# A change to a kernel

A Trainium2 kernel in Tile. Each change is traced through the code before it is run; then its result is given, and at the end why.

## The inputs

From the reference program:

~~~python
D_MODEL = 1024
BATCH = 1
SEQ = 1024
DEPTH = 1
DEC_BATCH = 8
DEC_SEQ = 1
PAST_LEN = 4096
PAGE_SIZE = 128
GDN_HEADS = 8
GDN_DK = 128
GDN_DV = 128
GDN_CONV = 4
GDN_CHUNK = 64
GDN_QK = GDN_HEADS * GDN_DK
GDN_V = GDN_HEADS * GDN_DV
GDN_CONV_CH = 2 * GDN_QK + GDN_V
SWA_Q_HEADS = 16
SWA_KV_HEADS = 4
SWA_GROUP = SWA_Q_HEADS // SWA_KV_HEADS
SWA_HD = 64
SWA_Q = SWA_Q_HEADS * SWA_HD
SWA_KV = SWA_KV_HEADS * SWA_HD
WINDOW = 128
D_FF = 2816
FFN_CONV = 3
IN_WIDTHS = (GDN_CONV_CH, GDN_V, GDN_HEADS, GDN_HEADS, SWA_Q, SWA_KV, SWA_KV, D_MODEL, D_MODEL)
IN_WIDTH = GDN_CONV_CH + GDN_V + 2 * GDN_HEADS + SWA_Q + 2 * SWA_KV + 2 * D_MODEL
EPS = 1e-6
kernel_name = "hybrid_gdn_swa_convffn_adaln_step"
_drawn_inputs = setup_inputs
def setup_inputs(seed: int = 0) -> dict:
    key = jax.random.key(seed)
    ks = jax.random.split(key, 32)
    f32 = jnp.float32
    D = D_MODEL
    def nrm(k, shape, s=1.0):
        return jax.random.normal(k, shape, f32) * s
    dt = jnp.exp(jax.random.uniform(ks[12], (DEPTH, GDN_HEADS), f32, math.log(1e-3), math.log(1e-1)))
    return {
        'x_prompt': nrm(ks[0], (BATCH, SEQ, D)),
        'x_sample': nrm(ks[1], (DEC_BATCH, DEC_SEQ, D)),
        'c_prompt': nrm(ks[2], (BATCH, D)),
        'c_sample': nrm(ks[3], (DEC_BATCH, D)),
        'state_gdn_S': nrm(ks[4], (DEPTH, DEC_BATCH, GDN_HEADS, GDN_DK, GDN_DV), 0.1),
        'state_gdn_conv': nrm(ks[5], (DEPTH, DEC_BATCH, GDN_CONV - 1, GDN_CONV_CH)),
        'cache_swa_k': nrm(ks[6], (DEPTH, DEC_BATCH, WINDOW, SWA_KV_HEADS, SWA_HD)),
        'cache_swa_v': nrm(ks[7], (DEPTH, DEC_BATCH, WINDOW, SWA_KV_HEADS, SWA_HD)),
        'state_ffn_conv': nrm(ks[8], (DEPTH, DEC_BATCH, FFN_CONV - 1, D_FF)),
        'w_mod': nrm(ks[9], (DEPTH, D, 6 * D), 0.5 * D ** -0.5),
        'b_mod': nrm(ks[10], (DEPTH, 6 * D), 0.02),
        'norm1_w': 1.0 + nrm(ks[11], (DEPTH, D), 0.05),
        'norm2_w': 1.0 + nrm(ks[13], (DEPTH, D), 0.05),
        'w_in': nrm(ks[14], (DEPTH, D, IN_WIDTH), D ** -0.5),
        'gdn_conv_w': nrm(ks[15], (DEPTH, GDN_CONV, GDN_CONV_CH), GDN_CONV ** -0.5),
        'gdn_a_log': jnp.log(jax.random.uniform(ks[16], (DEPTH, GDN_HEADS), f32, 1.0, 16.0)),
        'gdn_dt_bias': dt + jnp.log(-jnp.expm1(-dt)),
        'gdn_onorm_w': 1.0 + nrm(ks[17], (DEPTH, GDN_DV), 0.05),
        'w_gdn_out': nrm(ks[18], (DEPTH, GDN_V, D), GDN_V ** -0.5),
        'swa_sinks': nrm(ks[19], (DEPTH, SWA_Q_HEADS)),
        'w_swa_out': nrm(ks[20], (DEPTH, SWA_Q, D), SWA_Q ** -0.5),
        'w_o': nrm(ks[21], (DEPTH, D, D), D ** -0.5),
        'w_ffn_gate': nrm(ks[22], (DEPTH, D, D_FF), D ** -0.5),
        'w_ffn_up': nrm(ks[23], (DEPTH, D, D_FF), D ** -0.5),
        'ffn_conv_w': nrm(ks[24], (DEPTH, FFN_CONV, D_FF), FFN_CONV ** -0.5),
        'ffn_conv_b': nrm(ks[25], (DEPTH, D_FF), 0.02),
        'w_ffn_down': nrm(ks[26], (DEPTH, D_FF, D), D_FF ** -0.5),
        'final_norm_w': 1.0 + nrm(ks[27], (D,), 0.05),
    }
def setup_inputs(seed=0):
    import zlib
    import numpy as np
    out = dict(_drawn_inputs(seed))
    spreads = {}
    factors = {'gdn_onorm_w': 8.0, 'swa_sinks': 8.0, 'ffn_conv_b': 8.0}
    for name, (base, spread) in spreads.items():
        noise = np.random.default_rng([zlib.crc32(name.encode()), seed]).standard_normal(out[name].shape)
        drawn = base * np.exp(spread * noise) if base else spread * noise
        out[name] = __import__('jax').numpy.asarray(drawn.astype(out[name].dtype))
    for name, factor in factors.items():
        out[name] = (out[name] * factor).astype(out[name].dtype)
    return out
~~~

## The kernel

This version passes the check below. Parts that the changes do not touch are left out, as marked.

~~~python
from contextlib import ExitStack, nullcontext
from itertools import chain, islice
import concourse.bass as bass
import concourse.tile as tile
from concourse import mybir
from concourse.masks import make_identity
from concourse._compat import with_exitstack
F32 = mybir.dt.float32
F32R = mybir.dt.float32r
U32 = mybir.dt.uint32
AF = mybir.ActivationFunctionType
ALU = mybir.AluOpType
# ... lines 13 to 15 left out
P = 128
NP = 1024
NS = 8
NT = NP + NS
KC = 8
H = 8
NCH = 8
FT = 22
# ... lines 24 to 27 left out
QUARTERS = [(0, 256), (256, 256), (512, 260), (772, 260)]
HALF = [(0, 512), (512, 520)]
QW = 260
KEPT = {"ident", "ones", "mhalf", "phalf", "vecs", "fcw", "mT", "a2"}
COL_GATE, COL_BETA, COL_SQ = 3072, 4096, 4112
COL_SK, COL_SV, COL_GA, COL_GB = 5136, 5392, 5648, 6672
# ... lines 34 to 49 left out
class Step:
    def __init__(self, ctx, tc, I, O):
        self.ctx, self.tc, self.nc, self.I, self.O = ctx, tc, tc.nc, I, O
        self.cp = self.pool("cp", 1)
        self.dr = self.pool("dr", 1, DRAM)
        self.wctx, self.bctx = ExitStack(), ExitStack()
        self.b1 = self.pool("b1", 1, ctx=self.bctx, side="right")
        self.cp2 = self.pool("cp2", 1, ctx=self.wctx)
        self.where = self.pool("wp", 1, ctx=self.wctx), 2, 1
        self.pmm = self.pool("pmm", 2, PSUM)
        self.pmf = self.pool("pmf", 1, PSUM)
        self.mm, self.turn = [self.pmm], 0
        self.n, self.bufs = 0, {}
        self.lo_engine = None
        self.filler, self.ahead, self.fill_psum = iter(()), False, self.pmf
        self.steps, self.at, self.every = [], 0, 1
    def pool(self, name, bufs, space=None, ctx=None, side=None):
        kw = {} if space is None else {"space": space}
        if side:
            kw["side"] = side
        if space != DRAM:
            kw["reuse_waits"] = "tile"
        return (ctx or self.ctx).enter_context(self.tc.tile_pool(name=name, bufs=bufs, **kw))
    def t(self, pool, shape, tag, dt=F32, bufs=None):
        self.n += 1
        bufs = self.bufs.setdefault((id(pool), tag), bufs)
        kw = {} if bufs is None else {"bufs": bufs}
        return pool.tile(shape, dt, tag=tag, name=f"{tag}_{self.n}", **kw)
# ... lines 78 to 104 left out
    def split(self, hi, lo, x, eng=None):
        self.nc.scalar.activation(hi, x, AF.Copy)
        (eng or self.nc.vector).tensor_tensor(lo, x, hi.bitcast(F32), op=ALU.subtract)
    def load_split(self, pool, shape, src, tags, bufs, raws, home=None):
        raw = self.t(pool, shape, "raw", bufs=raws)
        self.w_load = self.nc.sync.dma_start(raw, src)
        hi, lo = (self.t(home or pool, shape, tag, F32R, bufs=None if home else bufs) for tag in tags)
        self.split(hi, lo, raw, self.lo_engine)
        return hi, lo
    def load_w(self, src, width=P, where=None, tags=("wh", "wl"), home=None):
        pool, bufs, raws = where or self.where
# ... lines 116 to 119 left out
        for _ in self.project_steps(*args, **kw):
# ... lines 121 to 140 left out
    def next_mm(self):
        self.turn = (self.turn + 1) % len(self.mm)
        return self.mm[self.turn]
    def mm3(self, ps, whi, wlo, xhi, xlo, first, last, **kw):
        mm = self.nc.tensor.matmul
        mm(ps, whi, xhi, start=first, stop=False, **kw)
        mm(ps, whi, xlo, start=False, stop=False, **kw)
        self.last_mm = mm(ps, wlo, xhi, start=False, stop=last, **kw).ins
# ... lines 149 to 151 left out
    def transpose(self, out, in_):
        p = in_.shape[0]
        self.nc.tensor.transpose(out, in_, self.ident[:p, :p])
    def vectors(self, pool, psum):
        nc, I = self.nc, self.I
        rows = self.t(pool, [P, 2, P], "pc")
# ... lines 158 to 166 left out
        ps = self.t(psum, [P, 512], "pt")
# ... lines 168 to 180 left out
        nc, I = self.nc, self.I
# ... lines 182 to 188 left out
        ps = self.t(psum, [P, KC, 9], "pt")
# ... lines 190 to 201 left out
        for lo in range(16, 48, 4):
# ... lines 203 to 205 left out
    def modulation(self, pool, psum, ptag, lo, tags, rtag):
        nc = self.nc
        ps = self.t(psum, [P, 512], ptag)
        w = self.I["w_mod"][0][:, lo * P:(lo + 4) * P].rearrange("(k p) c -> p k c", p=P)
        for k0 in range(0, KC, 4):
            ws = []
# ... lines 212 to 218 left out
        rows = self.t(pool, [P, 512], rtag)
        nc.vector.tensor_copy(rows, ps)
        ps = self.t(psum, [P, 4, 9], ptag)
# ... lines 222 to 241 left out
        lo, n = PARTS[t]
# ... lines 243 to 249 left out
    def modulate_part(self, pool, psum, t, xs, a, sh):
        nc = self.nc
        hi, lo = self.h[t]
# ... lines 253 to 273 left out
    def decays(self, pool, psum):
        nc, I = self.nc, self.I
        pool_, bufs, raws = self.where
# ... lines 277 to 281 left out
        for t, (lo, n) in enumerate(PARTS):
# ... lines 283 to 293 left out
        raw = self.t(pool, [P, 9, 16], "ko", bufs=1)
# ... lines 295 to 330 left out
        ps = self.t(self.pmf, [P, 512], "mm")
# ... lines 332 to 345 left out
        rows = self.t(pool, [64, 256], "ko", bufs=1)
# ... lines 347 to 358 left out
        nc, I = self.nc, self.I
# ... lines 360 to 370 left out
        self.first = self.first_head(pool)
# ... lines 372 to 378 left out
        mm, self.mm = self.mm, [self.pmm, self.pmm, self.pmf]
# ... lines 380 to 382 left out
        self.mm = mm
# ... lines 384 to 409 left out
        for _ in self.first:
# ... lines 411 to 415 left out
            self.conv_tile(pool, tile_, out, "raw")
# ... lines 417 to 436 left out
    def key_pair(self, pool, i, kx):
        nc = self.nc
        KH = [self.t(pool, [P, NP], "kh", F32R, bufs=2) for _ in range(2)]
        KL = [self.t(pool, [P, NP], "kl", F32R, bufs=2) for _ in range(2)]
        def k_out(t, ps):
            lo, n = PARTS[t]
            np_ = min(n, NP - lo)
            for s in range(2):
                a, b = slice(s * 64, s * 64 + 64), slice(64 - s * 64, 128 - s * 64)
                src = ps[a, :np_]
                hi = KH[s][a, lo:lo + np_]
# ... lines 448 to 458 left out
    def query_pair(self, pool, qt):
        nc = self.nc
        Qp = [self.t(pool, [P, NP], "qst", F32R, bufs=8) for _ in range(2)]
        def q_out(t, ps):
            lo, n = PARTS[t]
            np_ = min(n, NP - lo)
            for r in range(2):
                a, b = slice(r * 64, r * 64 + 64), slice(64 - r * 64, 128 - r * 64)
                hi = Qp[r][a, lo:lo + np_]
# ... lines 468 to 508 left out
        lo = max(0, n - 1) * P
# ... lines 510 to 555 left out
    def sample_cache(self, pool, psum, kx, vx):
        nc, I = self.nc, self.I
# ... lines 558 to 581 left out
        for hq in range(16):
            p, r, g = hq // 8, hq % 8, hq // 4
            src = self.qs[(hq % 2) * 64:(hq % 2) * 64 + 64, hq // 2, :]
            nc.vector.tensor_copy(qa[(g % 2) * 64:(g % 2) * 64 + 64, p, :, r], src)
        self.samples = kv, qa
    def sample_softmax(self, pool, psum):
        nc, I = self.nc, self.I
# ... lines 589 to 601 left out
        ps = self.t(self.pmf, [P, P], "mm")
# ... lines 603 to 605 left out
        for p in range(2):
            src = I["swa_sinks"][0][p * 8:p * 8 + 8].rearrange("(r o) -> r o", o=1)
# ... lines 608 to 614 left out
        nc.scalar.activation(pr, ps, AF.Exp, bias=sk[:, 3:4], accum_out=sk[:, 4:5])
# ... lines 616 to 618 left out
        ps = self.t(self.pmf, [P, P], "mm")
# ... lines 620 to 691 left out
        for _ in range(n):
# ... lines 693 to 695 left out
    def turn_rows(self, pool):
        nc, I = self.nc, self.I
        self.xT = self.t(self.dr, [KC, P, NT], "xT")
        def load(c):
            x = self.t(pool, [P, NP], "raw")
            w = min(P, NT - c)
            src = I["x_prompt"][0][c:c + P, :] if w == P else I["x_sample"].rearrange("b s d -> (b s) d")
            nc.sync.dma_start(x[:w], src)
            return x
        chunks = range(0, NT, P)
# ... lines 706 to 731 left out
    def delta_prepare(self, pool, psum, h):
        nc = self.nc
        K, Q, V = self.kqv[h]
        G = self.t(pool, [P, NCH, P], "G", bufs=1)
        rows = self.drow[h * NCH:(h + 1) * NCH]
# ... lines 737 to 743 left out
        for a, src in ((0, K), (1, Q)):
# ... lines 745 to 762 left out
        A = self.t(pool, [P, NCH, P], "A", bufs=2)
# ... lines 764 to 786 left out
    def delta_scan(self, pool, psum, h, prep):
        nc, sg = self.nc, self.sg
        (K, Qd, _), W = self.kqv[h], self.W
        _, kd, A, vn, n2, c1 = prep
        S = None
        self.steps, self.at, self.every = [], 0, 2
        def step(ins):
            if h + 2 >= H:
                self.steps.append(ins.ins)
# ... lines 796 to 924 left out
    def conv_states(self, pool, psum):
        nc, I = self.nc, self.I
# ... lines 927 to 929 left out
        for c0 in range(0, 24, 8):
            rows = self.t(pool, [24, NP], "vch")
# ... lines 932 to 953 left out
    def sample_delta(self):
        nc, I = self.nc, self.I
# ... lines 956 to 977 left out
        ps = self.t(self.psm, [P, 1], "mm")
# ... lines 979 to 997 left out
        rows = small(H, P, r=1)[:2 * NS]
        for h0 in (0, 4):
# ... lines 1000 to 1003 left out
            nc.scalar.copy(rows[:, h0:h0 + 4, :], ps)
            yield
        pks = self.t(self.psm, [P, H, NS, 2], "mm")
        for h in range(H):
            self.transpose(pks[:, h].rearrange("p b a -> p (b a)"), rows[:, h, :])
        yield
        pk, dl, o = small(H, NS, 2), small(H, NS), small(H, NS)
        nc.vector.tensor_tensor(pk, pks, bc(eg, 3, 2), op=ALU.mult)
        nc.vector.tensor_scalar_mul(dl, v, 0.5)
        nc.vector.tensor_tensor(dl, dl, pk[:, :, :, 0], op=ALU.subtract)
        nc.vector.tensor_tensor(dl, dl, beta, op=ALU.mult)
        yield
        ps = self.t(self.psm, [H * NS, P], "mm")
# ... lines 1017 to 1019 left out
        dlr = self.t(self.dr, [H, NS, P], "dlr")
# ... lines 1021 to 1023 left out
        nc.vector.tensor_tensor(o, o, pk[:, :, :, 1], op=ALU.add)
        nc.vector.tensor_tensor(pr, o, o, op=ALU.mult)
        yield
        ps = self.t(self.psm, [H * NS, 1], "mm")
# ... lines 1028 to 1033 left out
        nc.sync.dma_start(self.oa[:, :, NP:NT].rearrange("i p b -> p i b"), o)
        for h in range(H):
            if h % 4 == 0:
                yield
            db = self.t(self.b1, [P, KC, 384], "b1l0", F32R).bitcast(F32).rearrange("p k n -> p (k n)") if h == 0 else db
# ... lines 1039 to 1053 left out
    def rows_spread(self, dg, n):
        out = self.t(self.psm, [P, n], "mm")
        self.nc.tensor.matmul(out, self.ones[:n, :], dg[:n, :n], start=True, stop=True)
        return out
    def load_part(self, pool, src, t):
        lo, n = PARTS[t]
        hi = self.t(pool, [P, KC, n], f"b2h{t}", F32R, bufs=1)
        lw = self.t(pool, [P, KC, n], f"b2l{t}", F32R, bufs=1)
        raw = lw.bitcast(F32)
        for k in range(0, KC, 2):
            self.nc.sync.dma_start(raw[:, k:k + 2], src[k:k + 2, :, lo:lo + n].rearrange("k p n -> p k n"))
            self.split(hi[:, k:k + 2], lw[:, k:k + 2], raw[:, k:k + 2])
        return hi, lw
    def sigmoid(self, out, ps, th):
        self.nc.scalar.activation(th, ps, AF.Tanh, scale=0.5)
        self.nc.vector.tensor_scalar(out, th, 0.5, 0.5, op0=ALU.mult, op1=ALU.add)
    def weave(self, *streams):
        tc = self.tc
        p = end = tc.cur_priority
        for gen, start, step in streams:
            at = tc.cur_priority = p + start
            for _ in gen:
                if start < 10000:
                    end = max(end, tc.cur_priority)
                at += step
                tc.cur_priority = max(at, tc.cur_priority) if step == 1 else at
# ... lines 1080 to 1082 left out
    def later(self, f, by=1000000):
# ... lines 1084 to 1088 left out
    def gates(self):
        nc = self.nc
        self.sgb, self.sga = self.t(self.dr, [8, P, NT], "sgb"), self.t(self.dr, [8, P, NT], "sga")
        tiles = [(col + j * P, dst[j]) for col, dst in ((COL_GB, self.sgb), (COL_GA, self.sga)) for j in range(8)]
        load = lambda i: self.win(tiles[i][0], where=self.fill_where[i % len(self.fill_where)])
        ahead = None
        for i, (col, dst) in enumerate(tiles):
            w, ahead = ahead or load(i), None
            def out(t, ps):
                lo, n = PARTS[t]
                s = self.t(self.gt[0], [P, 384], self.gt[1], bufs={"gt": 2, "sgx": 3}.get(self.gt[1]))[:, :n]
                nc.scalar.activation(s, ps, AF.Tanh, scale=0.5)
                nc.gpsimd.tensor_scalar(s, s, 0.5, 0.5, op0=ALU.mult, op1=ALU.add)
                nc.sync.dma_start(dst[:, lo:lo + n], s)
            for t in range(3):
                for step in self.project_steps(w, self.h, out, (t,), self.fill_psum):
                    if self.ahead and ahead is None and i < 15:
                        ahead = load(i + 1)
                    yield
    def branches(self, pool, pool2):
        nc, I = self.nc, self.I
        ob = [self.load_part(pool2, self.ob, t) for t in range(3)]
        ub = [self.t(pool, [P, KC, n], f"t{t}", bufs=1) for t, (_, n) in enumerate(PARTS)]
        self.fill_where, self.gt, self.ahead, self.fill_psum = [self.where], (pool, "sgx"), True, None
        for _ in self.filler:
            pass
        samples = self.sample_delta()
        gate = lambda src, j, t: self.gate_part(pool, src[j][:, PARTS[t][0]:PARTS[t][0] + PARTS[t][1]], t)
        def yb_out(t, ps):
            nc.vector.tensor_tensor(ub[t][:, j, :], ps, gate(self.sgb, j, t), op=ALU.mult)
        def ya_out(t, ps):
# ... lines 1120 to 1123 left out
            for q, (lo, m) in enumerate(QUARTERS):
                c, e = max(lo, r0), min(lo + m, r0 + n)
                if c < e:
                    self.split(*(x[:, j, c - lo:e - lo] for x in self.mix[q]), u[:, c - r0:e - r0])
        for j in range(6):
            w = self.load_w(I["w_swa_out"][0][:, j * P:(j + 1) * P])
            for t in range(3):
                if j or t == 2:
                    with self.tc.issue_after(self.last_mm):
                        next(samples, None)
                self.project(w, ob, yb_out, (t,))
        w = [self.load_w(I["w_swa_out"][0][:, j * P:(j + 1) * P]) for j in (6, 7)]
        for _ in samples:
            pass
        oa = {}
        for t in range(3):
            for j in (6, 7):
                self.project(w[j - 6], ob, yb_out, (t,))
            oa[t] = self.load_part(pool2, self.oa, t)
        self.bctx.close()
        self.bm = self.pool("bm", 1, side="right")
        self.mix = [tuple(self.t(self.bm, [P, KC, QW], f"bm{x}{q}", F32R)[:, :, :n] for x in "hl")
                    for q, (_, n) in enumerate(QUARTERS)]
# ... lines 1147 to 1155 left out
    def gate_part(self, pool, src, t):
        s = self.t(pool, [P, 384], "sgx", bufs=3)[:, :PARTS[t][1]]
        self.nc.sync.dma_start(s, src)
        return s
    def pair_tiles(self, p):
        tags = ("bmh2", "bml2", "pk2", "pk3", "pk4", "pk5", "bmh3") if p else \
            ("bmh0", "bml0", "bmh1", "bml1", "pk6", "pk0", "pk1")
        return [self.room(tag, [P, KC, QW]) for tag in tags]
    def room(self, tag, shape):
        pool = self.bm if tag[0] == "b" else self.pk if int(tag[2]) < 4 else self.pk2
        return self.t(pool, shape, tag, F32R)
    def output_pass(self, pool, q):
        nc = self.nc
        lo, n = QUARTERS[q]
        x1 = self.x1[q // 2][:, :, lo - HALF[q // 2][0]:][:, :, :n]
        def add(t, ps):
            self.add_gated(t, ps, j, 16)
            sq = self.t(pool, [P, QW], "nsq" if j else "nss", bufs=2)[:, :n]
            if q == 3 and j > 4:
                nc.vector.tensor_tensor(sq, x1[:, j, :], x1[:, j, :], op=ALU.mult)
            else:
                nc.scalar.activation(sq, x1[:, j, :], AF.Square)
            if j == 0:
                self.squares[q] = [sq]
            elif j < 6:
                s = self.squares[q][0]
                nc.vector.tensor_tensor(s, s, sq, op=ALU.add)
            else:
                self.squares[q].append(sq)
        for j in range(8):
            if q == 0:
                self.wo.append(self.output_weights(j))
            nc.sync.dma_start(x1[:, j, :], self.xT[j][:, lo:lo + n])
            if q or j:
                self.project(self.wo[j], self.mix, add, parts=(q,), cols=QUARTERS)
            else:
                ps = self.t(self.next_mm(), [P, 512], "mm")[:, :n]
                (wh, wl), (xh, xl) = self.wo[0], self.mix[0]
                for i in range(3 * KC):
                    w, x, k = (wh, (xh, xl)[i % 2], i // 2) if i < 2 * KC else (wl, xh, i - 2 * KC)
                    nc.tensor.matmul(ps, w[:, k, :], x[:, k, :], start=i == 0, stop=i == 3 * KC - 1)
                add(0, ps)
            nc.sync.dma_start(self.x1d[j][:, lo:lo + n], x1[:, j, :])
            yield
    def output_weights(self, j):
        src = self.I["w_o"][0][:, j * P:(j + 1) * P]
        raw = self.t(self.pw, [P, NP], "raw", bufs=3)
        self.nc.sync.dma_start(raw.rearrange("p (k c) -> p k c", k=KC), src.rearrange("(k p) c -> p k c", p=P))
        if j in (0, 2):
            w = [self.t(self.pw, [P, NP], tag, F32R, bufs=1) for tag in (f"w{j}", f"w{j + 1}")]
        else:
            room = self.room(("pk0", "", "pk1", "pk2", "pk3", "pk4", "pk5")[j - 1], [P, KC * QW])
            w = room[:, :NP], room[:, NP:2 * NP]
        for c in (0, 512) if j == 0 else (slice(None),):
            c = c if j else slice(c, c + 512)
            self.split(*(x[:, c] for x in w), raw[:, c])
        return [x.rearrange("p (k c) -> p k c", k=KC) for x in w]
    def x1_cols(self, j, c, n):
        if len(self.x1) == 2:
            return self.x1[c // 512][:, j, c % 512:c % 512 + n]
        return self.x1[j][:, c:c + n]
    def add_gated(self, t, ps, j, m):
        nc = self.nc
        lo, n = QUARTERS[t]
        np_ = min(n, NP - lo)
        x = self.x1_cols(j, lo, n)
        nc.vector.scalar_tensor_tensor(x[:, :np_], ps[:, :np_], self.mT[:, m + j, 8:9], x[:, :np_],
                                       op0=ALU.mult, op1=ALU.add)
        if np_ < n:
            tmp = self.t(self.cp, [P, NS], "gtmp", bufs=2)
            nc.vector.tensor_tensor(tmp, ps[:, np_:n], self.mT[:, m + j, 0:8], op=ALU.mult)
            nc.vector.tensor_tensor(x[:, np_:n], x[:, np_:n], tmp, op=ALU.add)
    def second_norm(self, pool, psum, t):
        nc = self.nc
        sh = self.mT[:, 24:32, :]
        lo, n = QUARTERS[t]
        np_ = min(n, NP - lo)
        p = t // 2
        x = self.x1[p][:, :, lo - HALF[p][0]:][:, :, :n]
# ... lines 1235 to 1237 left out
        r = self.t(psum, [P, 512], "nr", bufs=1)
        ss = r[:, 384:388]
        sqs = self.squares[t]
        for c in range(nc_):
            w = min(P, n - c * P)
            for i, sq in enumerate(sqs):
# ... lines 1244 to 1253 left out
        self.norm_at.append(nc.tensor.matmul(r[:, :n], self.ones, dg.rearrange("p c i -> p (c i)")[:, :n],
                                             start=True, stop=True))
        yield
        for k0 in (0, 4):
            xk = x[:, k0:k0 + 4, :]
            nc.vector.tensor_tensor(xk, xk, bc(r[:, :n], 1, 4), op=ALU.mult)
            if np_ < n:
                xs = xk[:, :, np_:]
                nc.vector.tensor_tensor(xs, xs, self.a2[:, k0:k0 + 4, 0:8], op=ALU.mult)
                nc.vector.tensor_tensor(xs, xs, sh[:, k0:k0 + 4, 0:8], op=ALU.add)
            for k in range(4):
                nc.scalar.activation(xk[:, k, :np_], xk[:, k, :np_], AF.Identity, scale=self.a2[:, k0 + k, 8:9],
                                     bias=sh[:, k0 + k, 8:9])
            yield
    def operands(self, pool, p, stage):
        n = QUARTERS[2 * p][1]
        x1 = self.x1[p]
        a1, a2, b1, b2 = (x1[:, k:k + 4, c:c + n] for c in (0, n) for k in (0, 4))
# ... lines 1272 to 1274 left out
        if stage == 0:
            self.split(*ops[0], a1)
            yield
            self.split(*ops[1], a2)
            yield
            return
        d = self.t(pool, [P, 4, QW], "td", bufs=1)[:, :, :n]
        minus = lambda out, x, y: self.nc.vector.tensor_tensor(out, x, y, op=ALU.subtract)
        minus(a1, b1, a1)
        self.split(*ops[3], a1)
        yield
        minus(d, b2, a1)
        self.split(*ops[2], d)
        yield
        minus(b1, b2, b1)
        self.split(*ops[4], b1)
        yield
        minus(a2, a2, d)
        self.split(*ops[5], a2)
        yield
        self.split(*ops[6], b2)
        yield
    def ffn_states(self, pool, psum):
        nc, I = self.nc, self.I
        fcw = self.fcw
        src = I["state_ffn_conv"][0].rearrange("b j c -> (b j) c")
# ... lines 1301 to 1303 left out
        for c0 in range(0, FT, KC):
            m = min(KC, FT - c0)
            rows = self.t(self.pw, [16, NP], "raw", bufs=3)
            nc.sync.dma_start(rows[:, :m * P], src[:, c0 * P:(c0 + m) * P])
            tp = self.t(psum, [P, KC, 16], "wv", bufs=2)
            for c in range(m):
                self.transpose(tp[:, c, :], rows[:, c * P:(c + 1) * P])
# ... lines 1311 to 1318 left out
    def pair_weights(self, pool, w, f, eng=None):
        raw = []
        for k in (0, 512):
            raw.append(self.t(self.pw, [P, 4, 2 * P], "raw", bufs=3))
            self.nc.sync.dma_start(raw[-1], w[k:k + 512, f * P:(f + 2) * P].rearrange("(k p) c -> p k c", p=P))
        (a0, a1), (b0, b1) = ((r[:, :, :P], r[:, :, P:]) for r in raw)
        n = [0]
        def calc(x, y, op):
            s = self.t(self.pw, [P, 4, P], "ws", bufs=3)
            (eng or self.nc.gpsimd).tensor_tensor(s, x, y, op=op)
            return s
        def put(x):
            t = self.t(self.pw if n[0] < 4 else pool, [P, 2, 4, P], f"w{n[0]}", F32R, bufs=1)
            n[0] += 1
            self.split(t[:, 0], t[:, 1], x)
            return t[:, 0], t[:, 1]
        out = [put(a0), put(b0)]
        s1 = calc(a1, b1, ALU.add)
        s2 = calc(s1, a0, ALU.subtract)
        out += [put(s2), put(s1)]
        s3 = calc(a0, a1, ALU.subtract)
        s4 = calc(b0, s2, ALU.subtract)
        return out + [put(s3), put(b1), put(s4)]
    def pair_product(self, psum, w, pairs, evac, after={}):
        nc = self.nc
        bank = lambda pl, tag, n: self.t(pl, [P, 512], tag, bufs=2)[:, :n]
        width = [QUARTERS[2 * p][1] for p in range(2)]
        x, v, y, r = {}, {}, {}, {}
        def product(ps, p, i, first=True):
            (wh, wl), (xh, xl) = w[i], self.X[p][i]
            kw = {} if first else {"skip_group_check": True}
            with self.tc.issue_after(after[i].ins) if i in after else nullcontext():
                for k in range(4):
                    self.mm3(ps, wh[:, k, :], wl[:, k, :], xh[:, k, :], xl[:, k, :], first and k == 0, k == 3, **kw)
        def keep(p, i):
            self.turn = (self.turn + 1) % KC
            r[p, i] = self.copies[:, self.turn, :width[p]]
            nc.scalar.copy(r[p, i], x[p])
        for p in pairs:
            x[p] = bank(self.pmm, "mm", width[p])
            product(x[p], p, 0)
            keep(p, 0)
        for p in pairs:
            y[p] = bank(psum, "wy", width[p])
# ... lines 1363 to 1367 left out
        for p in pairs:
            v[p] = bank(psum, "wv", width[p])
# ... lines 1370 to 1380 left out
    def ffn_gate_up(self, pool, pool2, psum, f, w, first):
        nc, I = self.nc, self.I
        fcw = self.fcw
        z = [self.t(pool, [P, NT + 2], "fz", bufs=2) for _ in range(2)]
        for i in range(2):
            nc.gpsimd.memset(z[i][:, 0:2], 0.0)
        a = [self.act_tile(pool2) for _ in range(2)]
        done = {}
        def gate(p, i, q, ps, r):
            lo, n = QUARTERS[2 * p + q]
            zq = z[i][:, 2 + lo:2 + lo + n]
            if r is None:
# ... lines 1393 to 1395 left out
            done[p, i] = done.get((p, i), 0) + 1
            if done[p, i] == 2:
                conv(p, i)
        def conv(p, i):
            c, n = HALF[p]
# ... lines 1401 to 1403 left out
            nc.vector.tensor_scalar(ai[:, c:e], zi[:, 2 + c:2 + e], col(2), col(3), op0=ALU.mult, op1=ALU.add)
            for j in (0, 1):
                nc.vector.scalar_tensor_tensor(ai[:, c:e], zi[:, j + c:j + e], col(j), ai[:, c:e],
                                               op0=ALU.mult, op1=ALU.add)
            if p:
                nc.gpsimd.tensor_copy(self.fzl[:, f + i, :], zi[:, NP:NP + 10])
                nc.vector.scalar_tensor_tensor(ai[:, NP:], zi[:, 2 + NP:], col(2), self.fsp[:, f + i, :],
                                               op0=ALU.mult, op1=ALU.add)
# ... lines 1412 to 1417 stand in the diff
        self.pair_product(psum, w, (1,) if first else (0, 1), gate)
        w = self.pair_weights(pool, I["w_ffn_up"][0], f, nc.vector if first else None)
        def up(p, i, q, ps, r):
            lo, n = QUARTERS[2 * p + q]
            aq = a[i][:, lo:lo + n]
            if r is not None:
                nc.vector.tensor_tensor(r, ps, r, op=ALU.add)
# ... lines 1425 to 1488 stand in the diff
            m = min(4, FT - c0)
            tp = self.t(psum, [10, 4, P], "wv", bufs=2)
            for c in range(m):
                self.transpose(tp[:, c, :], self.fzl[:, c0 + c, :])
            zr = self.t(self.pw, [10, 4 * P], "ws", bufs=3)
            nc.vector.tensor_copy(zr[:, :m * P], tp[:, :m].rearrange("r c i -> r (c i)"))
            nc.sync.dma_start(self.O[10][0, 0][:, c0 * P:(c0 + m) * P], zr[0:2, :m * P])
            nc.sync.dma_start(self.O[11][0][:, 1, c0 * P:(c0 + m) * P], zr[2:10, :m * P])
    def norm_rows(self, pool, psum, chunks):
        nc, I = self.nc, self.I
        if not self.fw:
            self.fw = self.t(pool, [P, NP], "fw", bufs=1)
            nc.sync.dma_start(self.fw, I["final_norm_w"].unsqueeze(0).broadcast_to([P, NP]))
        m, w = len(chunks), min(P, NT - chunks[0])
        ss = self.t(pool, [P, 6, 2], "yss", bufs=2)[:w]
        tiles, ys = [], [self.t(self.pw, [P, NP], "raw", bufs=3)[:w] for _ in chunks]
        squares = {3: (0, 0), 6: (4, 1), 7: (7, 2)} if m > 1 else {3: (0, 0), 7: (4, 1)}
        for j in range(8):
# ... lines 1507 to 1513 stand in the diff
                    sq = self.t(self.pw, [P, 4, P], "ws", bufs=3)[:w, :j + 1 - a]
                    nc.scalar.activation(sq, ps[:, a % 4:j % 4 + 1, :], AF.Square, accum_out=ss[:, i, n:n + 1])
            if j == 6 and m > 1:
# ... lines 1517 to 1523 stand in the diff
            nc.vector.scalar_tensor_tensor(ss[:, 3, :], ss[:, 2, :], 1.0 / NP, ss[:, 0, :], op0=ALU.mult, op1=ALU.add)
        else:
            nc.vector.tensor_tensor(ss[:, 2, :1], ss[:, 0, :1], ss[:, 1, :1], op=ALU.add)
            nc.vector.tensor_scalar(ss[:, 3, :1], ss[:, 2, :1], 1.0 / NP, EPS, op0=ALU.mult, op1=ALU.add)
        self.power(ss[:, 4, :m], ss[:, 3, :m], self.mhalf)
        for n, (c, y) in enumerate(zip(chunks, ys)):
# ... lines 1530 to 1536 stand in the diff
                else:
                    nc.vector.scalar_tensor_tensor(y[:, s], tiles[q][n].rearrange("p k i -> p (k i)"), r,
                                                   self.fw[:w, s], op0=ALU.mult, op1=ALU.mult)
                    if m > 1:
                        nc.sync.dma_start(dst[:, s], y[:, s])
            if m == 1:
                nc.sync.dma_start(dst, y)
        yield
    def second_half(self):
        nc, S = self.nc, ExitStack
        with S() as c:
            self.pk, self.pw, self.pk2 = (self.pool(name, 1, ctx=c) for name in ("pk", "pw", "pk2"))
            self.where = self.pw, 1, 3
# ... lines 1550 to 1556 stand in the diff
                    xl = self.pool("xl", 1, ctx=left)
                    self.x1 = [self.t(pl, [P, KC, n], "x1") for pl, (_, n) in zip((xl, xr), HALF)]
                    self.x1d = self.t(self.dr, [KC, P, NT], "x1d")
                    self.squares, self.X, self.wo = {}, {}, []
                    norm = lambda q: self.second_norm(xr, psum, q)
                    self.weave((chain(*(self.output_pass(xr, q) for q in range(4))), 0, 1),
                               (self.ffn_states(xr, psum), 300, 30),
                               (chain(norm(0), self.operands(xr, 0, 0)), 250, 10),
                               (chain(norm(1), self.operands(xr, 0, 1)), 490, 20),
                               (chain(norm(2), self.operands(xr, 1, 0)), 730, 120))
                with S() as left:
                    pool = self.pool("pf", 1, ctx=left)
                    w = self.pair_weights(pool, self.I["w_ffn_gate"][0], 0, nc.vector)
                    last, ops = norm(3), self.operands(xr, 1, 1)
                    self.weave((chain(islice(last, 3), islice(ops, 1), last, ops), -100, 1))
                    right.close()
                    xp = self.pool("xj", 1, ctx=c, side="right")
                    xj = [self.t(xp, [P, NT], f"x1_{j}") for j in range(2)]
# ... lines 1575 to 1585 stand in the diff
            x1 = {j: self.t(pool, [P, NT], f"x1_{j}") for j in (5, 6, 7, 2, 3, 4)}
            self.x1 = xj + [x1[j] for j in range(2, 8)]
            self.fw = None
            self.ffn_down(pool, psum)
    def run(self):
        S, nc = ExitStack, self.nc
        self.constants()
        with S() as ca:
            with S() as c:
                pool, psum = self.pool("p2", 1, ctx=c), self.pool("q2", 1, PSUM, ctx=c)
                for tag, bufs in dict(qst=8, raw=2, kh=2, kl=2, E=3, obt=2, pp=2, pc=2, o=2).items():
# ... lines 1597 to 1600 left out
                for lo in (8, 12, 0, 4):
                    self.modulation(pool, psum, "sc", lo, (("qst", 8),), "mrows")
                    if lo == 8:
                        self.junk = self.t(pool, [P, NP], "vch", bufs=1)
                        xs = self.norm_part(pool, self.load_rows(pool, 0, ("raw", "raw", "V")))
                    if lo == 12:
                        self.a1 = self.norm_scale("a1", 8, self.n1w)
                        self.early = [self.win(COL_SK)]
                    if lo == 0:
                        self.early.append(self.win(COL_SQ))
                with self.tc.issue_after(self.mod_load.ins):
                    self.xs = {1: self.load_rows(pool, 1, ["qst"] * 3)}
                    self.junk = self.t(pool, [P, NP], "qst", bufs=8)
                    self.early.append(self.win(COL_SV, tags=("wmh", "wml"), home=pool))
                    self.early.append(self.win(COL_SQ + P, tags=("obt", "obt"), home=pool))
                self.xs[2] = self.load_rows(pool, 2, ("raw", "raw", "V"))
                self.modulate_part(pool, psum, 0, xs, self.a1, 0)
# ... lines 1618 to 1623 left out
            with S() as c:
# ... lines 1625 to 1630 left out
                for h in range(H):
                    if h + 2 == H:
                        self.fill_where, self.fill_psum = [self.fill_side, self.where], None
                        self.mm = [self.pmm, self.pmm, self.pmf]
# ... lines 1635 to 1637 left out
                    if h + 2 < H:
                        streams[1:1] = [(self.head_projections(pa, pool, h), 500, 100)]
                        streams.append((self.pieces(3), 10000, 100))
                    else:
                        streams[1:1] = [(self.delta_gate(pa, pool, h), 500, 1)]
                        streams.append((self.head_projections(pa, pool, h), 600, 100))
                    if h + 1 < H:
                        streams.append((self.delta_prepare(pool, psum, h + 1), 250, 1))
                    if h + 2 == H:
                        streams.append((self.last_rows(pa), 700, 50))
                    self.weave(*streams)
                    self.steps = []
            self.a2 = self.norm_scale("a2", 32, self.n2w)
        with S() as c:
            pool2, pool = self.pool("p6b", 1, ctx=c), self.pool("p6", 1, ctx=c)
            self.psm, more = self.pool("qs", 2, PSUM, ctx=c), self.pool("qb", 2, PSUM, ctx=c)
            mm, self.mm = self.mm, [self.pmm, self.pmm, self.pmf, more, more]
            self.branches(pool, pool2)
            self.mm = mm
# ... lines 1657 to 1662 left out
_INS = ['x_prompt', 'x_sample', 'c_prompt', 'c_sample', 'state_gdn_S', 'state_gdn_conv', 'cache_swa_k',
        'cache_swa_v', 'state_ffn_conv', 'w_mod', 'b_mod', 'norm1_w', 'norm2_w', 'w_in', 'gdn_conv_w',
        'gdn_a_log', 'gdn_dt_bias', 'gdn_onorm_w', 'w_gdn_out', 'swa_sinks', 'w_swa_out', 'w_o',
        'w_ffn_gate', 'w_ffn_up', 'ffn_conv_w', 'ffn_conv_b', 'w_ffn_down', 'final_norm_w']
# ... lines 1667 to 1672 left out
def kernel(**inputs):
# ... lines 1674 to 1680 left out
    for name in _INS:
        a = _np.ascontiguousarray(inputs[name])
        arrays[f"in_{name}_dram"] = a
        ins[name] = nc.dram_tensor(f"in_{name}_dram", a.shape, _mybir.dt.from_np(a.dtype), kind="ExternalInput").ap()
    for i, (shape, dtype) in enumerate(_OUTS):
        dt = _mybir.dt.from_np(_np.dtype(dtype))
        outs.append(nc.dram_tensor(f"out_{i}_dram", shape, dt, kind="ExternalOutput").ap())
# ... lines 1688 to 1691 left out
~~~

## The check

Each version is built for the chip and then run in the instruction-level simulator with its race detector on. The run must end, and the outputs must be finite and agree with the reference within bounds. A version can fail by a data race, a semaphore race, a deadlock, NaN or inf, wrong values, a read of memory that it has not written, or a refusal by the build. The simulator fills memory that was never written with NaN and refuses most reads of bytes that still belong to an earlier tile. Tile gives a tile its slot at its first write; tiles of one tag take their slots in the order in which the code first writes them, while other ready work may be reordered; a deadlock over slots is found when the kernel is built.

## Change 1, to the kernel above

~~~diff
--- before.py
+++ after.py
@@ -1412,6 +1412,7 @@
             th = zi[:, c:c + n]
             nc.scalar.activation(th, ai[:, c:c + n], AF.Tanh)
             nc.vector.scalar_tensor_tensor(ai[:, c:c + n], th, 1.0, ai[:, c:c + n], op0=ALU.add, op1=ALU.mult)
+        self.down_weights(f // 2, 0)
         if first:
             ss, r = self.norm_at
             self.pair_product(psum, w, (0,), gate, {2: ss, 4: r})
@@ -1425,64 +1426,113 @@
                 ps = r
             nc.vector.tensor_tensor(aq, aq, ps, op=ALU.mult)
             done[p, i] += 1
-            if done[p, i] == 4:
-                c, n = HALF[p]
-                nc.sync.dma_start(self.act[f + i][:, c:c + n], a[i][:, c:c + n])
+            if done[p, 0] == done[p, 1] == 4:
+                self.act_operands(p, f // 2, a)
+        self.down_weights(f // 2, 256)
         self.pair_product(psum, w, (0, 1), up)
+    def act_operands(self, p, g, a):
+        nc = self.nc
+        c, n = HALF[p][0], QUARTERS[2 * p][1]
+        (a1, b1), (a2, b2) = ((x[:, c:c + n], x[:, c + n:c + 2 * n]) for x in a)
+        x2, x3, x4, x5 = (self.temps[:, i * QW:i * QW + n] for i in range(4))
+        minus = lambda out, x, y: nc.gpsimd.tensor_tensor(out, x, y, op=ALU.subtract)
+        minus(x3, b1, a1)
+        minus(x2, b2, x3)
+        minus(x4, b2, b1)
+        minus(x5, a2, x2)
+        dst = lambda i: self.xd[i, g][:, c // 2:c // 2 + n]
+        for i, x in ((0, a1), (1, a2), (6, b2)):
+            nc.sync.dma_start(dst(i), x)
+        nc.gpsimd.dma_start(self.xd[2:6, g, :, c // 2:c // 2 + n].rearrange("i p n -> p i n"),
+                          self.temps[:, :4 * QW].rearrange("p (i n) -> p i n", i=4)[:, :, :n])
+    def down_weights(self, g, c):
+        nc = self.nc
+        w = self.temps[:, 4 * QW:4 * QW + NP].rearrange("p (r h c) -> p r h c", r=2, h=2)
+        (a0, a1), (b0, b1) = ([w[:, r, h] for h in range(2)] for r in range(2))
+        for r in range(2):
+            src = self.I["w_ffn_down"][0][(2 * g + r) * P:(2 * g + r + 1) * P, :]
+            nc.sync.dma_start(w[:, r], src.rearrange("p (h c) -> p h c", h=2)[:, :, c:c + 256])
+        for out, x, y, op in ((b1, a1, b1, ALU.add), (a1, a0, a1, ALU.subtract), (a0, b1, a0, ALU.subtract),
+                              (b0, b0, a0, ALU.subtract)):
+            nc.gpsimd.tensor_tensor(out, x, y, op=op)
+        for r in range(2):
+            nc.gpsimd.dma_start(self.wd2[r, :, g, :, c:c + 256].rearrange("h p c -> p h c"), w[:, r])
     def act_tile(self, pool):
         return self.t(pool, [P, NT], "fa", bufs=2)
     def ffn_down(self, pool, psum):
         nc, I = self.nc, self.I
-        turn = 6
-        rooms = [(self.pk if i < 4 else self.pk2, f"pk{i}") for i in range(7)] + [None], \
-            [(self.bm, f"bm{x}{t}") for t in range(4) for x in "hl"][:7] + [(pool, "dy")]
-        def room(i, f, n):
-            if not rooms[i][f % 8]:
-                return [self.t(self.pw, [P, n], tag, F32R, bufs=1) for tag in ("w0", "w1")]
-            pl, tag = rooms[i][f % 8]
-            t = self.t(pl, [P, KC, QW], tag, F32R).rearrange("p k n -> p (k n)")
-            return t[:, 0:n], t[:, n:2 * n]
-        for f0, f1 in ((0, 4), (4, 8), (8, 12), (12, 16), (16, 18), (18, FT)):
-            fs = range(f0, f1)
-            ws, acts = [], []
-            for f in fs:
-                raw = self.t(self.pw, [P, NP], "raw", bufs=3)
-                nc.sync.dma_start(raw, I["w_ffn_down"][0][f * P:(f + 1) * P, :])
-                ws.append(room(0, f, NP))
-                self.split(*ws[-1], raw)
-                if f % 2 == 0:
-                    raws = self.t(self.bm, [P, KC, QW], "bml3", F32R).bitcast(F32).rearrange("p k n -> p (k n)")
-                raw = raws[:, f % 2 * NT:f % 2 * NT + NT]
-                nc.sync.dma_start(raw, self.act[f])
-                acts.append(room(1, f, NT))
-                self.split(*acts[-1], raw)
-                if f == 0:
-                    for j in range(2, 8):
-                        nc.scalar.dma_start(self.x1[j], self.x1d[j])
-            last = f1 == FT
-            if last:
-                self.ffn_rows(pool, psum)
-            order = [(j, t) for t in (2, 3, 0, 1) for j in range(8)] if last else \
-                [(j, t) for j in range(8) for t in range(4)]
-            for j, t in order:
-                c, n = QUARTERS[t]
-                if last:
-                    ps = self.t(self.next_mm(), [P, 512], "mm")[:, :n]
-                else:
-                    turn = (turn + 1) % 7
-                    pl, tag = ((self.pmm, "mm"), (psum, "wv"), (psum, "wy"), (self.pmf, "mm"))[turn % 4]
-                    ps = self.t(pl, [P, 512], tag, bufs=1 if pl is self.pmf else 2)[:, :n]
-                for i, ((wh, wl), (ah, al)) in enumerate(zip(ws, acts)):
-                    self.mm3(ps, wh[:, j * P:(j + 1) * P], wl[:, j * P:(j + 1) * P], ah[:, c:c + n], al[:, c:c + n],
-                             i == 0, i == len(acts) - 1)
-                self.add_gated(t, ps, j, 40)
-                if last and t == 1:
-                    rows = self.norm_rows(pool, psum, [2 * P, 3 * P]) if j == 0 else rows
-                    next(rows, None)
-                elif last and j == 7:
-                    for c in (2 * t * P, (2 * t + 1) * P) + ((NP,) if t == 3 else ()):
-                        for _ in self.norm_rows(pool, psum, [c]):
-                            pass
+        G = FT // 2
+        tags = ("bmh0", "bmh2", "bml0", "bml2", "bmh1", "pk2", "bml1", "pk3", "pk6", "pk4", "pk0", "pk5", "pk1", "bmh3",
+                "bml3")
+        order = (0, 2, 4, 5, 3, 6, 1)
+        home = {0: (0, 0), 2: (0, 1), 4: (1, 1), 5: (1, 0), 3: (1, 1), 6: (0, 1), 1: (0, 0)}
+        plain, mixed = {0: (0, 0), 1: (1, 0), 5: (1, 1)}, {2: (0, 0), 4: (0, 1), 6: (1, 0), 3: (1, 1)}
+        steps = [(i, g) for i in order for g in range(G)]
+        n = 2 * QW - 4
+        ready = {}
+        def fetch(s):
+            i, g = steps[s]
+            raw = self.t(self.pw, [P, n + 512], "raw", bufs=3) if s % 5 < 3 else self.t(pool, [P, n + 512], "dr", bufs=2)
+            if i in plain:
+                r, h = plain[i]
+                src = I["w_ffn_down"][0][(2 * g + r) * P:(2 * g + r + 1) * P, 512 * h:512 * h + 512]
+            else:
+                r, h = mixed[i]
+                src = self.wd2[r, h, g]
+            nc.sync.dma_start(raw[:, n:], src)
+            nc.sync.dma_start(raw[:, :n], self.xd[i, g])
+            room = self.room(tags[s % 15], [P, KC * QW])
+            hi, lo = room[:, :n + 512], room[:, n + 512:2 * (n + 512)]
+            self.split(hi, lo, raw)
+            ready[s] = hi, lo
+            if s == 2:
+                for j in (2, 3, 4, 5, 6, 7):
+                    nc.scalar.dma_start(self.x1[j], self.x1d[j])
+        def step(s, ps, p, j, first, last):
+            hi, lo = ready[s]
+            x, w = slice(256 * p, 256 * p + 256 + 4 * p), slice(n + j * P, n + j * P + P)
+            kw = {"skip_group_check": True} if steps[s][0] in (2, 4, 5, 6) else {}
+            self.mm3(ps, hi[:, w], lo[:, w], hi[:, x], lo[:, x], first, last, **kw)
+        def banks():
+            tiles = [(self.pmm, "mm"), (psum, "wv"), (psum, "wy"), (self.pmm, "mm"), (psum, "wv"), (psum, "wy"),
+                     (self.pmf, "mm"), (psum, "nr")]
+            return {(p, j): self.t(*pt_, bufs=1 if k > 5 else 2) for k, ((p, j), pt_) in
+                    enumerate(((pj, (pl, [P, 512], tag)) for pj, (pl, tag) in
+                               zip(((p, j) for j in range(4) for p in range(2)), tiles)))}
+        def take(ps, i, p, j):
+            d, q = home[i]
+            t = 2 * p + q
+            self.add_gated(t, ps[:, :QUARTERS[t][1]], j + 4 * d, 40)
+        ahead, done = 14, 0
+        for s in range(len(steps) - G):
+            i, g = steps[s]
+            while done < min(s + ahead, len(steps)):
+                fetch(done)
+                done += 1
+            if g == 0 and i in (0, 3):
+                b = banks()
+            for (p, j), ps in b.items():
+                step(s, ps[:, :256 + 4 * p], p, j, g == 0 and i in (0, 3), g == G - 1)
+                if g == G - 1:
+                    take(ps, i, p, j)
+        while done < len(steps):
+            fetch(done)
+            done += 1
+        self.ffn_rows(pool, psum)
+        tail = self.norm_rows(pool, psum, [0, P])
+        chunks = [2 * P, 3 * P, 7 * P, NP, 4 * P, 5 * P, 6 * P]
+        for k, (p, j) in enumerate((p, j) for p in (1, 0) for j in range(4)):
+            ps = self.t(*((self.pmm, [P, 512], "mm"), (self.pmf, [P, 512], "mm"))[k % 3 == 2], bufs=1 if k % 3 == 2 else 2)
+            for g in range(G):
+                step(len(steps) - G + g, ps[:, :256 + 4 * p], p, j, g == 0, g == G - 1)
+            take(ps, 1, p, j)
+            for c in chunks[k:k + 1] if k < 4 else chunks[4:] if k == 4 else ():
+                for _ in self.norm_rows(pool, psum, [c]):
+                    pass
+            for _ in range({5: 6, 6: 1}.get(k, 0)):
+                next(tail)
+        for _ in tail:
+            pass
     def ffn_rows(self, pool, psum):
         nc = self.nc
         for c0 in range(0, FT, 4):
@@ -1507,7 +1557,7 @@
             if j % 4 == 0:
                 tiles.append([self.t(psum, [P, 4, P], "wy" if j else "wv", bufs=2)[:w] for _ in chunks])
             for c, ps in zip(chunks, tiles[-1]):
-                self.transpose(ps[:, j % 4, :], self.x1_cols(j, c, w))
+                self.transpose(ps[:, j % 4, :], self.x1_cols((j + 4) % 8, c, w))
             if j in squares:
                 a, i = squares[j]
                 for n, ps in enumerate(tiles[-1]):
@@ -1517,7 +1567,7 @@
                 nc.vector.tensor_tensor(ss[:, 0, :], ss[:, 0, :], ss[:, 1, :], op=ALU.add)
                 nc.vector.tensor_scalar(ss[:, 0, :], ss[:, 0, :], 1.0 / NP, EPS, op0=ALU.mult, op1=ALU.add)
                 for ps, y in zip(tiles[0], ys):
-                    nc.vector.tensor_tensor(y[:, :512], ps.rearrange("p k i -> p (k i)"), self.fw[:w, :512], op=ALU.mult)
+                    nc.vector.tensor_tensor(y[:, 512:], ps.rearrange("p k i -> p (k i)"), self.fw[:w, 512:], op=ALU.mult)
             if j < 7:
                 yield
         if m > 1:
@@ -1530,7 +1580,7 @@
             r = ss[:, 4, n:n + 1]
             dst = self.O[0][0][c:c + P, :] if c < NP else self.O[1].rearrange("b s d -> (b s) d")
             for q in (0, 1):
-                s = slice(512 * q, 512 * q + 512)
+                s = slice(512 - 512 * q, 1024 - 512 * q)
                 if m > 1 and q == 0:
                     nc.scalar.activation(y[:, s], y[:, s], AF.Copy, scale=r)
                     nc.scalar.dma_start(dst[:, s], y[:, s])
@@ -1550,7 +1600,8 @@
             psum = self.pool("q7", 1, PSUM, ctx=c)
             self.fzl = self.t(self.pk, [P, FT, 10], "fzl")
             self.fsp = self.t(self.pk, [P, FT, NS], "fsp")
-            self.act = self.t(self.dr, [FT, P, NT], "act")
+            self.xd = self.t(self.dr, [7, FT // 2, P, NT // 2], "xd")
+            self.wd2 = self.t(self.dr, [2, 2, FT // 2, P, 512], "wd2")
             with S() as right:
                 xr = self.pool("xr", 1, ctx=right, side="right")
                 with S() as left:
@@ -1575,11 +1626,11 @@
                     with S() as right2:
                         pool2 = self.pool("pa", 1, ctx=right2, side="right")
                         self.copies = self.t(self.bm, [P, KC, QW], "bml3", F32R).bitcast(F32)
+                        self.temps = self.t(pool2, [P, KC * QW], "r")
                         for f in range(0, FT, 2):
                             if f == 2:
                                 for j in range(2):
                                     nc.sync.dma_start(xj[j], self.x1d[j])
-                                self.copies = self.t(pool2, [P, KC, QW], "r")
                             self.ffn_gate_up(pool, pool2, psum, f,
                                              w if f == 0 else self.pair_weights(pool, self.I["w_ffn_gate"][0], f), f == 0)
             pool = self.pool("pd", 1, ctx=c)
~~~

### Trace

1. Hunks in order.
- `ffn_gate_up`: two calls `self.down_weights(f // 2, 0)` and `(f // 2, 256)`. The store to `self.act` becomes `act_operands`, fired on `done[p, 0] == done[p, 1] == 4`.
- New `act_operands` and `down_weights`: GpSimd arithmetic in `self.temps`, DMAs to DRAM `xd` and `wd2`.
- `ffn_down` rewritten: 7 products × 11 groups = 77 steps, 15 room tags, tags `raw` and `dr`, eight PSUM banks.
- `norm_rows`: column blocks taken as `(j + 4) % 8`; the `y` halves are swapped.
- `second_half`: `xd`, `wd2` replace `act`; `temps` takes tag `r` at once, and `copies` stays in `bml3`.

2. Shapes in `temps`. The tile has KC*QW = 2080 columns. Operands use 4*260 = 1040, weights 1040 to 2064, so it fits. `w[:, r]` is [128, 2, 256], and the source view `[:, :, c:c + 256]` is the same. GpSimd touches SBUF only, which the Trainium skill's page on GPSIMD allows. Columns 256 to 259 of each operand slot are unwritten for p = 0, but the DMA slices `[:, :, :n]` with n = 256 there. Nothing unwritten is read.

3. Weight combinations. Is an in-place operation done in the wrong order? With a0, a1 the halves of row block 0 and b0, b1 of row block 1: b1 becomes a1+b1 (s1); a1 becomes a0−a1 (s3); a0 becomes s1−a0 (s2); b0 becomes b0−s2 (s4). s3 is formed before a0 is overwritten. `mixed` maps 2 to (0,0), 4 to (0,1), 6 to (1,0), 3 to (1,1), which are s2, s3, s4, s1. `plain` reads a0, b0, b1 from the input itself. This agrees with the list of `pair_weights`.

4. Activations. x3 = b1−a1, x2 = b2−x3, x4 = b2−b1, x5 = a2−x2, stored as `xd[2:6]` in order x2, x3, x4, x5; 0, 1, 6 are a1, a2, b2. `operands` gives the same seven. Columns: p = 0 writes 0:256, p = 1 writes 256:516, and NT // 2 = 516. For p = 1 the halves are 512:772 and 772:1032, so the samples are included.

5. Does the trigger fire once, with both tiles complete? `gate` brings each count to 2 for both p (with `first`, through (0,) and then (1,)), and `up` to 4. The equality first holds when the second tile finishes and no later increment occurs. Both tiles are final, since `tensor_tensor(aq, aq, ps)` precedes the increment.

6. Algebra of `ffn_down`. Order 0, 2, 4, 5 accumulates in one bank; `start` is set only for i = 0, g = 0. Values taken: M0 into (0,0), M0+M2 into (0,1), +M4 into (1,1), +M5 into (1,0). A fresh group at i = 3 gives M3 into (1,1), then M3+M6 into (0,1). Last, M1 into (0,0). With x5 negated by construction, the (1,0) block is U3+M5, as needed. So C11 = M0+M1, C12 = M0+M2+M3+M6, C22 = M0+M2+M4+M3. All four blocks close.

7. PSUM banks. `banks()` takes two `mm` of `pmm`, two `wv`, two `wy`, one `mm` of `pmf` and one `nr`: 8 tiles of 512 fp32, one bank each. The Trainium skill's PSUM page says that a first matmul clears a whole bank's bits; each live tile has its own bank, so no group clears another. The take after i = 0, g = 10 reads a bank that i = 2 then accumulates into. It is the same tile, so the read and later write are ordered, and the data and bits stay. The second `banks()` call comes at s = 44, after all takes of i = 5, so the slots can be released.

8. Rooms. `fetch` runs to s+14: at s = 0 steps 0 to 13; at s = 20 step 33, whose tag index is 3, held before by step 18, which is finished in code order. At s = 65, `done` reaches 77. The tail holds steps 66 to 76, eleven tags. Each room uses 2*1028 = 2056 of 2080 columns. Staging: s%5 < 3 uses three `raw`, the others two `dr`; each is consumed by its split directly. No slot cycle appears.

9. Is `bml3` free for `copies` during the whole loop? `pair_tiles` names `bmh2, bml2, bmh3, bmh0, bml0, bmh1, bml1` from `bm`, not `bml3`. In `ffn_down`, `bml3` first serves step 14, fetched at s = 1, after the last `up` in code order. Tile waits for its release. `r` now holds `temps` only, and is allocated before the first `down_weights`.

10. DRAM. `xd[i, g]` is read whole after both p writes; `wd2[r, h, g]` is read after both c = 0 and c = 256. All are accesses of DRAM pool tiles, for which Tile makes the waits, including across the GpSimd and SP queues. Indices g = 0 to 10 are covered by f = 0, 2, ..., 20.

11. Tail order. For i = 1 the (p, j) order is p = 1, then p = 0; it completes quarters t = 2 and t = 0 for j = 0 to 3. Chunks 2P and 3P lie in t = 1, 7P and NP in t = 3, all complete before. Chunk 6P covers 768 to 895 and so needs 768:772 of t = 2; it runs at k = 4, after all of p = 1. The tail generator's six nexts at k = 5 read x1 indices 4, 5, 6, 7, 0, 1; index 1 was taken just before. The next at k = 6 reads 2, and index 3 is read after k = 7. No stale block is read.

12. `norm_rows`. `tiles[0]` now holds columns 512 to 1023, so `y[:, 512:]` and `s = slice(512 - 512 * q, ...)` agree for q = 0 and 1. Slots: `ys` takes at most two of three `raw`; `wv` and `wy` have two each, enough for m = 2. The generator first runs at k = 5, after the single chunks.

13. Space. `raw` grows from 4096 to 4112 bytes, three slots: 48 bytes, or 96 with padding to 32. In the gate/up phase: pk 34864, pw 34816, pk2 24960, bm 66560, fz and w4 to w6 20560, xj 8256, pa 16576, together 206592 before growth, against about 212800 usable. `cp` is partly in left-out lines; its printed tiles suggest a few KiB. In the down phase `dr` (8224) replaces `dy` (8320). Growth is small, but a residual risk remains.

14. Weighing. No fault was found. The riskiest new access is the reuse of accumulating banks across products with reads in between; it is closed by one tile per bank and by `start` only at `g == 0 and i in (0, 3)`. Next is the tail's reading of unfinished blocks, closed by the nexts at k = 5 and 6. The forecast is a pass.

Verdict before the run: it passes the check (chance of passing: 84 in 100).

### Result

The version passed the check.

## Why change 1 passed

A near version deadlocked:

~~~text
DeadlockException: Deadlock detected!
Tile wv_3029_23677 (needed by I-23678, InstMatmult from kernel.py::154) is waiting for a slot of tag 'wv' of pool 'q7' (bufs=2); all of that tag's slots are held by wv_3022_23626, wv_3023_23627.
Tile wy_3034_23698 (needed by I-23700, InstMatmult from kernel.py::154) is waiting for a slot of tag 'wy' of pool 'q7' (bufs=2); all of that tag's slots are held by wy_3031_23684, wy_3033_23697.
If the tiles on a line above must be live at the same time, raise bufs= for their tag or give some of them another tag.
  line 1742, in kernel: with _tile.TileContext(nc, schedule_with_timeline_sim=True) as tc:
~~~

From that version to this one (the hunks that bear on the fault; 4 others are left out):

~~~diff
--- before.py
+++ after.py
@@ -1527,12 +1527,9 @@
                 step(len(steps) - G + g, ps[:, :256 + 4 * p], p, j, g == 0, g == G - 1)
             take(ps, 1, p, j)
-            if k < 7:
-                for _ in self.norm_rows(pool, psum, chunks[k:k + 1]):
+            for c in chunks[k:k + 1] if k < 4 else chunks[4:] if k == 4 else ():
+                for _ in self.norm_rows(pool, psum, [c]):
                     pass
-            if k > 2:
-                next(tail, None)
-            if k == 3:
-                for _ in range(3):
-                    next(tail)
+            for _ in range({5: 6, 6: 1}.get(k, 0)):
+                next(tail)
         for _ in tail:
             pass
~~~

The weakest place is the tail of `ffn_down`, where one two-chunk `norm_rows` generator and seven single-chunk calls share tag `wv` and tag `wy`, two slots each. The generator takes both `wv` slots at its j = 0 and frees them only at `if j == 6 and m > 1`. Before that, at j = 4, it needs both `wy` slots.

The rule comes from the message: all slots of a tag are held, and the needed tile waits. In the near version `if k > 2` and `if k == 3` together ran the generator through j = 0 to 3 at k = 3, and the single chunk of k = 4 came next. Likely wv_3022 and wv_3023 are the generator's, wv_3029 and wy_3031 the single chunk's, and wy_3033 and wy_3034 the generator's again. Counting the `self.t` calls between them gives these numbers. The single chunk frees wy_3031 only after using wv_3029, and the generator's last read of `wv`, at j = 6, is written after wy_3034 is needed and is the first write of its `raw` tiles, which must follow the single chunk's first write of its own, made only after wv_3029 is used: a cycle.

This version prevents it with `chunks[4:] if k == 4` and `{5: 6, 6: 1}.get(k, 0)`: every single chunk is written before the generator's first `next`, and no single chunk is written after it. Creating `tail` before the loop runs none of its body. The other hunks between the two versions are not printed; the message names no other tag.

On a chip. No chip run of this version is shown, and a pass in the simulator leaves that open.

The trace in hindsight. The forecast was right. Step 12 decided it with "The generator first runs at k = 5, after the single chunks", though it did not say that the pair keeps `wv` until j = 6, and step 14 ranked bank reuse and unfinished blocks above this risk. Step 8 is false in "At s = 65, `done` reaches 77": min(s + 14, 77) is 77 first at s = 63. The result settles the space doubt of step 13, which rested on left-out `cp` lines, and the slot question.

To carry over. When a generator is interleaved with other calls that use the same tile tags, list which slots it holds at each pause and check that no call written during the pause needs them before the generator can free them.
